# A change to a kernel

A Trainium2 kernel in raw Bass. Each change is traced through the code before it is run; then its result is given, and at the end why.

## The inputs

From the reference program:

~~~python
D_MODEL = 1024
BATCH = 1
SEQ = 256
DEPTH = 2
D_MIX = D_MODEL
GROUP_W = D_MIX // 4
ROPE_THETA = 500000.0
NORM_EPS = 1e-6
Q_BLOCK = 128
NEG = -1e30
FORCE = 1e4
F32 = jnp.float32
MLA_HEADS = 4
MLA_NOPE = 64
MLA_ROPE = 32
MLA_V = GROUP_W // MLA_HEADS
MLA_Q_RANK = 192
MLA_KV_RANK = 128
NSA_HEADS = 4
NSA_HD = GROUP_W // NSA_HEADS
NSA_ROT = NSA_HD // 4
CMP_STRIDE = 16
CMP_LEN = 2 * CMP_STRIDE
SEL_LEN = 64
SEL_TOPN = 16
WINDOW = 512
LRU_W = GROUP_W
LRU_BLOCKS = 4
LRU_BW = LRU_W // LRU_BLOCKS
LRU_C = 8.0
CONV_W = 4
SSD_HEADS = 4
SSD_HD = GROUP_W // SSD_HEADS
SSD_GROUPS = 2
SSD_STATE = 128
SSD_CHUNK = 128
SSD_DI = SSD_HEADS * SSD_HD
SSD_XBC = SSD_DI + 2 * SSD_GROUPS * SSD_STATE
MLA_COLS = MLA_Q_RANK + MLA_KV_RANK + MLA_ROPE
NSA_COLS = NSA_HEADS * NSA_HD + 6 * NSA_HD + 3 * NSA_HEADS
LRU_COLS = 2 * LRU_W
SSD_COLS = SSD_DI + SSD_XBC + SSD_HEADS
IN_COLS = MLA_COLS + NSA_COLS + LRU_COLS + SSD_COLS
D_FF = 3584
N_EXPERTS = 8
TOP_K = 2
~~~

The reference program's inputs, by name, type and shape:

~~~text
x: float32 [1, 256, 1024]
positions: int32 [256]
norm_mix: float32 [2, 1024]
w_in: float32 [2, 1024, 2544]
mla_q_norm: float32 [2, 192]
mla_w_uq: float32 [2, 192, 384]
mla_kv_norm: float32 [2, 128]
mla_w_ukv: float32 [2, 128, 512]
nsa_cmp_pe: float32 [2, 2, 32, 64]
nsa_w_cmp: float32 [2, 2, 2048, 64]
lru_conv_w: float32 [2, 4, 256]
lru_conv_b: float32 [2, 256]
lru_w_gate: float32 [2, 2, 4, 64, 64]
lru_b_gate: float32 [2, 2, 256]
lru_lambda: float32 [2, 256]
ssd_conv_w: float32 [2, 4, 768]
ssd_conv_b: float32 [2, 768]
ssd_dt_bias: float32 [2, 4]
ssd_a_log: float32 [2, 4]
ssd_d: float32 [2, 4]
group_norm: float32 [2, 4, 256]
w_out: float32 [2, 1024, 1024]
norm_ffn: float32 [2, 1024]
ffn_w_gate: float32 [1, 1024, 3584]
ffn_w_up: float32 [1, 1024, 3584]
ffn_w_down: float32 [1, 3584, 1024]
moe_router: float32 [1, 1024, 8]
moe_w_gate: float32 [1, 8, 1024, 3584]
moe_w_up: float32 [1, 8, 1024, 3584]
moe_w_down: float32 [1, 8, 3584, 1024]
norm_final: float32 [1024]
~~~

## The kernel

This version passes the check below. Parts that the changes do not touch are left out, as marked.

~~~python
from contextlib import ExitStack
import numpy as np
import concourse.bass as bass
from concourse import mybir
F32 = mybir.dt.float32
F32R = mybir.dt.float32r
I32 = mybir.dt.int32
U32 = mybir.dt.uint32
BF16 = mybir.dt.bfloat16
ALU = mybir.AluOpType
ACT = mybir.ActivationFunctionType
AX = mybir.AxisListType
P = 128
# ... lines 14 to 18 left out
HD, NROT, NH = 64, 16, 4
CSTRIDE, CLEN = 16, 32
SSD_H, SSD_G = 4, 2
GW = 256
RING = 7
SLOT = 2048
FC = 512
SPLIT = 3
W_OUT_ORDER = (2, 0, 3, 1)
def trunk(nc, x, positions, norm_mix, w_in, mla_q_norm, mla_w_uq, mla_kv_norm, mla_w_ukv, nsa_cmp_pe,
# ... lines 29 to 32 left out
    S = x.shape[1]
    L = norm_mix.shape[0]
    TB = S // P
    KT = D // P
    FF = ffn_w_gate.shape[2]
    NCH = FF // FC
    FT = FC // P
    NE = moe_w_gate.shape[1]
    NC = S // CSTRIDE - 1
# ... lines 42 to 59 left out
    with ctx:
# ... lines 61 to 68 left out
        ones = sb("ones", [P, P])
# ... lines 70 to 73 left out
        kcT = sb("kcT", [P, NC])
        vc = sb("vc", [P, HD])
# ... lines 76 to 81 left out
        w_cmp = sb("w_cmp", [P, CLEN, HD])
        pe_row = sb("pe_row", [CLEN, L, P])
        pe_t = sb("pe_t", [P, L, CLEN])
# ... lines 85 to 104 left out
        flag = sb("flag", [P, 1])
# ... lines 106 to 120 left out
        xbc = work[:, 3 * (3 + S):9 * (3 + S)].rearrange("p (i t) -> p i t", i=6)[:, :, 0:S]
        yd = work[:, 0:TB * GW].rearrange("p (t c) -> p t c", t=TB)
        xraw = take(6, 3 + S)
# ... lines 124 to 158 left out
        cin = slot1[:, 0:CLEN * NC].rearrange("p (j n) -> p j n", j=CLEN)
        xtok, xdt, dec1 = (slot1[:, CLEN * NC + i * TB * GW:CLEN * NC + (i + 1) * TB * GW] for i in range(3))
        xtok, xdt = (v.rearrange("p (t c) -> p t c", t=TB) for v in (xtok, xdt))
# ... lines 162 to 186 left out
        oa = take(TB, GW)
# ... lines 188 to 196 left out
        lt1, lt2 = (hn[:, 1, i * 2 * S:(i + 1) * 2 * S].rearrange("p (i t) -> p i t", i=2) for i in range(2))
        lrstd = lt2[:, 0, :]
        la, ld, lb, lgate = (hT[:, 2 * i:2 * i + 2, :] for i in range(4))
# ... lines 200 to 247 left out
        for_act, act_took = sem("for_act"), sem("act_took")
        lam_args, lam_logs, half_b_ready = sem("lam_args"), sem("lam_logs"), sem("half_b_ready")
        rope_args, trig_ready = sem("rope_args"), sem("trig_ready")
        ms_ready, rstd_ready = sem("ms_ready"), sem("rstd_ready")
# ... lines 252 to 254 left out
        qk_roped, nsa_roped, cin_ready, gate_th = sem("qk_roped"), sem("nsa_roped"), sem("cin_ready"), sem("gate_th")
        cmp_ready, rows_ready, masked = sem("cmp_ready"), sem("rows_ready"), sem("masked")
        o_ready, yn_ready, yT_ready = sem("o_ready"), sem("yn_ready"), sem("yT_ready")
        lru_conv, ssd_conv = sem("lru_conv"), sem("ssd_conv")
        lru_vec, lru_act, ssd_vec, ssd_act = sem("lru_vec"), sem("lru_act"), sem("ssd_vec"), sem("ssd_act")
# ... lines 260 to 323 left out
        mark = {}
        block = ctx.enter_context(nc.Block())
        @block.tensor
        def _(pe):
            gave, given, used_banks = [0, 0], [0, 0], [0, 0]
# ... lines 329 to 332 left out
            def bank(pool):
                k = 4 * pool + used_banks[pool] % 4
                used_banks[pool] += 1
                claim(k)
                return banks[k]
# ... lines 338 to 342 left out
            def give(mm, who, b):
                given[who] += 1
                s = (for_dve, for_act)[who]
                mm.then_inc(s, 1)
                taken(who, b, s, given[who])
# ... lines 348 to 380 left out
            def ffn(n, base, x_hi, x_lo, u0, s0, more=None):
# ... lines 382 to 393 left out
                def down(c, h):
                    if h == 0:
                        pe.wait_ge(hidT_lo_ready, s0 + n * (c + 1))
                    last = c == NCH - 1 and h == 1
# ... lines 398 to 443 left out
            for l in range(L):
# ... lines 445 to 447 left out
                def by_token(p, n, between=None):
                    b = [bank(1), bank(1)]
                    for h in range(2):
                        if h == 1 and between is not None:
                            between()
                        for low in (False, True):
                            w = parts_of(p, p, h, low).rearrange("p (k n) -> p k n", k=4)
                            for tb in range(TB):
                                t = slice(tb * P, (tb + 1) * P)
                                for k in range(4):
                                    mm = products3(b[tb][:, 0:n], hT_hi[:, 4 * h + k, t], hT_lo[:, 4 * h + k, t],
                                                   w[:, k, 0:n], h == 0 and k == 0, h == 1 and k == 3, low)
                                if h == 1 and low and tb == 0:
# ... lines 461 to 467 stand in the diff
                            pe.wait_ge(hT_lo_ready, 8 * l + 2 * h + 2)
                        for low in (False, True):
                            w = parts_of(p, p, h, low).rearrange("p (k n) -> p k n", k=4)
                            for i in range(4):
                                o = b[i][:, 0:S]
                                for k in range(4):
                                    start, stop = h == 0 and k == 0, h == 1 and k == 3
                                    if z and i >= 2:
                                        t = slice((i - 2) * P, (i - 1) * P)
                                        mm = products3(o, hT_hi[:, 4 * h + k, t], hT_lo[:, 4 * h + k, t],
                                                       w[:, k, GW:2 * GW], start, stop, low)
                                        continue
                                    wk = w[:, k, i * P:(i + 1) * P]
                                    mm = pe.matmul(o, wk, hT_hi[:, 4 * h + k, :],
                                                   start=start and not low, stop=stop and low)
                                    if not low:
# ... lines 484 to 489 stand in the diff
                                given_by_unit(p + 2, who, b[3])
                            if after is not None and (h, low) in after:
                                after[h, low]()
                def turn_latents():
                    pe.wait_ge(cn_ready, l + 1)
                    b = bank(0)
# ... lines 496 to 499 left out
                    give(mm, 0, b)
                    b = bank(0)
# ... lines 502 to 540 left out
                def turn_qk():
                    pe.wait_ge(qk_roped, l + 1)
                    for src in (qtok, kcat):
                        for hp in range(2):
                            b = bank(0)
                            for i in range(2):
                                for tb in range(TB):
                                    mm = pe.transpose(b[0:QK, (2 * i + tb) * P:(2 * i + tb + 1) * P],
                                                      src[:, tb, 2 * hp + i, :], ident[:, :])
                            give(mm, 1, b)
                    mark["qk", l] = gave[1]
                def scores(n):
                    br, tb = AJ[n]
                    t0, t1 = tb * P, (tb + 1) * P
# ... lines 555 to 561 stand in the diff
                    for g in range(4 // per):
                        b = bank(0)
                        pe.matmul(b[:, 0:per * nk].rearrange("p (h k) -> p h k", h=per), ident_b[:, :], bias,
                                  start=True, stop=False)
                        for i in range(per):
                            h = g * per + i
                            q, k = {"mla": (qT[0:QK, h, t0:t1], kT[0:QK, h, 0:nk]),
                                    "cmp": (nqT[0:HD, h, t0:t1], kcT[0:HD, :]),
                                    "sel": (nqT[0:HD, h, t0:t1], ksT[0:HD, 0:nk]),
                                    "win": (nqT[0:HD, h, t0:t1], kwT[0:HD, 0:nk])}[br]
                            mm = pe.matmul(b[:, i * nk:(i + 1) * nk], q, k, start=False, stop=(i == per - 1))
                        give(mm, 1, b)
                    mark["scores", l, n] = gave[1]
                def turn_probs(n, pool=1):
                    br, tb = AJ[n]
                    pe.wait_ge(act_took, mark["scores", l, n])
                    nb = 1 if br == "cmp" else tb + 1
                    if br == "cmp":
                        pe.wait_ge(masked, 2 * l + tb + 1)
                    rows = NC if br == "cmp" else P
                    for g in range(nb):
                        b = bank(pool)
                        for i in range(4):
                            h, kb = divmod(4 * g + i, nb)
                            mm = pe.transpose(b[0:rows, i * P:(i + 1) * P],
                                              prob[:, n % 2, h, kb * P:kb * P + rows], ident[:, :])
                        give(mm, 1, b)
                    mark["probT", l, n] = gave[1]
# ... lines 590 to 596 stand in the diff
                    for h in range(4):
                        for kb in range(nb):
                            i = h * nb + kb
                            rows = NC if br == "cmp" else P
                            v = {"mla": vtok[:, kb, h, :], "cmp": vc[0:NC, :],
                                 "sel": utok[:, kb, KV0 + 3 * HD:KV0 + 4 * HD],
                                 "win": utok[:, kb, KV0 + 5 * HD:KV0 + 6 * HD]}[br]
                            mm = pe.matmul(b[:, h * HD:(h + 1) * HD], probT[0:rows, n % 2, i * P:(i + 1) * P], v,
# ... lines 605 to 624 stand in the diff
                    for g in range(2):
                        b = bank(1)
                        for i in range(2):
                            mm = pe.matmul(b[:, i * S:(i + 1) * S], lru_w[:, l, g, i, :], xb[:, i, :], start=True,
                                           stop=True)
                        give(mm, 1, b)
                    mark["lgate", l] = gave[1]
                def ssd_sums():
                    pe.wait_ge(ssd_act, 2 * l + 2)
                    b = bank(0)
                    for tb in range(TB):
                        for i in range(2):
                            mm = pe.transpose(b[:, tb * GW + i * P:tb * GW + (i + 1) * P],
                                              xbc[:, i, tb * P:(tb + 1) * P], ident[:, :])
                    give(mm, 0, b)
                    pe.wait_ge(ssd_vec, 4 * l + 2)
                    b = bank(0)
                    pe.matmul(b[:, 0:SSD_H], upper[:, :], dts[:, 5, 0, :], start=True, stop=True)
                    pe.matmul(b[:, SSD_H:2 * SSD_H], ones[:, :], dts[:, 5, 0, :], start=True, stop=False)
                    give(pe.matmul(b[:, SSD_H:2 * SSD_H], upper[:, :], dts[:, 5, 1, :], start=False, stop=True), 0, b)
                    for hp in range(2):
                        b = bank(1)
                        for i in range(2):
                            h = 2 * hp + i
                            da = [dts[:, 5, tb, h:h + 1].broadcast_to([P, P]) for tb in range(TB)]
                            pe.matmul(b[:, i * S:i * S + P], da[0], upper[:, :], start=True, stop=True)
                            pe.matmul(b[:, i * S + P:(i + 1) * S], da[0], ones[:, :], start=True, stop=False)
                            mm = pe.matmul(b[:, i * S + P:(i + 1) * S], da[1], upper[:, :], start=False, stop=True)
                        give(mm, 1, b)
                    mark["dec", l] = gave[1]
                def ssd_cb():
                    for sb_ in range(TB):
                        b = bank(0)
                        n = S - sb_ * P
                        for g in range(SSD_G):
                            mm = pe.matmul(b[:, g * n:(g + 1) * n], xbc[:, 2 + g, sb_ * P:(sb_ + 1) * P],
                                           xbc[:, 4 + g, sb_ * P:S], start=True, stop=True)
                        give(mm, 0, b)
# ... lines 663 to 673 left out
                def lru_square():
                    pe.wait_ge(lru_act, 5 * l + 4)
                    b = bank(0)
                    for i in range(2):
                        mm = pe.matmul(b[:, 0:S], ones[:, :], lt1[:, i, :], start=(i == 0), stop=(i == 1))
                    give(mm, 0, b)
# ... lines 680 to 688 left out
                def project_output(i):
# ... lines 690 to 693 left out
                    last = i == 3
                    order = [(tb, low) for tb in range(TB) for low in (False, True)] if last else \
                        [(tb, low) for low in (False, True) for tb in range(TB)]
                    for tb, low in order:
                        w = parts_of(p, p, i, low).rearrange("p (k n) -> p k n", k=2)
                        for half in range(2):
                            for k in range(2):
                                kk, t = 2 * W_OUT_ORDER[i] + k, slice(tb * P, (tb + 1) * P)
                                mm = products3(banks[4 + 2 * tb + half][:, :], yT_hi[:, kk, t], yT_lo[:, kk, t],
                                               w[:, k, half * 512:(half + 1) * 512], i == 0 and k == 0,
                                               last and k == 1, low)
                        if last and low and tb == 0:
                            mm.then_inc(proj_done, 1)
                    mm.then_inc(units_used, 1)
                by_channel(p, 0, 0, first=True)
                by_token(p + 2, UA)
                mark["ua", l] = gave[1]
                lru_gates()
                by_token(p + 4, UB + SSD_H, between=turn_latents)
# ... lines 713 to 737 stand in the diff
                        project_output(0)
                products(6)
                turn_probs(7, 0)
                turn_output(2)
# ... lines 742 to 747 left out
                pe.wait_ge(act_took, gave[1])
                pe.wait_ge(dve_took, gave[0])
# ... lines 750 to 831 left out
        def _(sp):
# ... lines 833 to 850 left out
            def first_loads(l, wg, wu, wd):
                for at in range(3):
                    wait_free(BASE_FFN[l] + at)
                    if at == 0:
                        sp.wait_ge(dve_took, mark["pv", l, 1])
                    if at == 1:
                        sp.wait_ge(ssd_vec, 4 * l + 4)
                    if at == 2:
                        sp.wait_ge(act_took, mark["probT", l, len(AJ) - 1])
                        out_load(l, 3)
                        sp.wait_ge(dve_took, mark["pv", l, len(AJ) - 1])
# ... lines 862 to 865 left out
            def ffn_load(wg, wu, wd, at, p):
                (w, c), h = FFN_ORDER[at // 2], at % 2
                if w == "down":
                    r0 = c * FC + h * 256
                    dst, src = slot_r(p), wd[r0:r0 + 256, :]
                else:
                    dst = slot_k(p)
                    src = (wg if w == "gate" else wu)[h * 512:(h + 1) * 512, c * FC:(c + 1) * FC]
                sp.dma_start(dst, src.rearrange("(k p) n -> p k n", p=P)).then_inc(slot_full[p % RING], 16)
# ... lines 875 to 883 left out
            def rows(name, src, n, cols=P):
                r0 = PR[name]
                sp.dma_start(prow[r0:r0 + n, :, 0:cols], src).then_inc(prow_in, 16)
# ... lines 887 to 925 left out
        def _(pool):
            chain = [0]
            def link(ins):
                chain[0] += 1
                ins.then_inc(pool_chain, 1)
                pool.wait_ge(pool_chain, chain[0])
            pool.dma_start(pos_i[:, :], positions.rearrange("(t p) -> p t", p=P),
                           allow_slow_non_contiguous=True).then_inc(pos_in, 16)
            def mixer_weights(l):
                pool.dma_start(w_uq[:, :, :], mla_w_uq[l].rearrange("(i p) n -> p i n", p=96)).then_inc(mixw_in, 16)
                pool.dma_start(w_ukv[:, :], mla_w_ukv[l]).then_inc(mixw_in, 16)
                for i in range(2):
                    pool.dma_start(w_cmp[i * HD:(i + 1) * HD, :, :],
                                   nsa_w_cmp[l, i].rearrange("(j d) e -> d j e", d=HD)).then_inc(mixw_in, 16)
# ... lines 940 to 965 left out
            def roots(c0, n):
# ... lines 967 to 969 left out
                pool.tensor_tensor(rstd[:, c0:c0 + n], stat[:, c0:c0 + n], minus_half[:, 0:n], ALU.pow)\
                    .then_inc(rstd_ready, 1)
            for l in range(L):
# ... lines 973 to 975 left out
                if l == 0:
                    for i, src in enumerate((ssd_dt_bias, ssd_a_log, ssd_d)):
                        pool.dma_start(ssd_par[:, :, i, :], src[:, :].partition_broadcast(P)).then_inc(misc_in, 16)
# ... lines 979 to 985 left out
                if l == 0:
# ... lines 987 to 990 left out
                    pool.wait_ge(*filled_by[0][mark["cmp", 0] - 1][:2])
# ... lines 992 to 1024 left out
        def _(act):
            chain = [0]
            took = [0]
            def link(ins):
                chain[0] += 1
                ins.then_inc(act_chain, 1)
                act.wait_ge(act_chain, chain[0])
            def filled():
                s, value, b = filled_by[1][took[0]]
                act.wait_ge(s, value)
                took[0] += 1
                return b
# ... lines 1037 to 1045 left out
            def split(p, dmas=1, n=512):
                fills[p % RING] += 16 * dmas
                act.wait_ge(slot_full[p % RING], fills[p % RING])
                if p >= SPLIT:
                    act.wait_ge(units_used, used_before(p))
                dst = w_hi[:, split_slot(p), :].rearrange("p (k n) -> p k n", k=4)
                act.activation(dst[:, :, 0:n], slot_k(p)[:, :, 0:n], ACT.Copy).then_inc(hi_ready, 1)
            def split_input(norm):
                for g in range(4):
                    act.wait_ge(dve_took, mark["turned", norm, g])
# ... lines 1056 to 1059 left out
                def split(at):
                    i = (base + at) % RING
                    landed[i] += 16
                    if at < ahead:
                        return
                    act.wait_ge(slot_full[i], fill0 + (filled0[i] + landed[i]))
                    act.wait_ge(units_used, u0 + (at - SPLIT + 1))
                    act.activation(w_hi[:, (base + at) % SPLIT, :], ring[:, i, :], ACT.Copy).then_inc(hi_ready, 1)
# ... lines 1068 to 1091 left out
            for l in range(L):
# ... lines 1093 to 1100 left out
                if l == 0:
                    for tb in range(TB):
                        act.wait_ge(rstd_ready, tb + 1)
# ... lines 1104 to 1120 left out
                def keep_tokens(unit, n):
                    for tb in range(TB):
                        b = filled()
                        act.activation(utok[:, tb, unit * UA:unit * UA + n], b[:, 0:n], ACT.Copy)\
                            .then_inc(act_took, 1)
                    act.wait_ge(act_took, took[0])
# ... lines 1127 to 1133 left out
                for g in range(2):
# ... lines 1135 to 1138 left out
                    e.then_inc(act_took, 1)
                act.wait_ge(lru_vec, 5 * l + 1)
                act.activation(lgate[:, :, :], lgate[:, :, :], ACT.Tanh, scale=float(np.sqrt(2 / np.pi)))\
                    .then_inc(lru_act, 1)
                split(p + 6)
                act.wait_ge(lru_vec, 5 * l + 2)
                act.activation(lt2[:, :, :], la[:, :, :], ACT.Tanh, scale=0.5)
                act.activation(ld[:, :, :], la[:, :, :], ACT.Exp).then_inc(lru_act, 1)
# ... lines 1147 to 1154 left out
                for tb in range(TB):
# ... lines 1156 to 1158 left out
                    act.activation(qtok[:, tb, :, :], b[:, 0:MLA_H * QK].rearrange("p (h d) -> p h d", h=MLA_H),
                                   ACT.Copy).then_inc(act_took, 1)
                    v = filled()[:, :].rearrange("p (h d) -> p h d", h=MLA_H)
                    act.activation(kcat[:, tb, :, 0:NOPE], v[:, :, 0:NOPE], ACT.Copy)
                    act.activation(vtok[:, tb, :, :], v[:, :, NOPE:], ACT.Copy).then_inc(act_took, 1)
# ... lines 1164 to 1167 left out
                for hp in range(2):
                    b = filled()
                    act.activation(nqT[0:HD, 2 * hp:2 * hp + 2, :],
                                   b[0:HD, :].rearrange("p (h t) -> p h t", h=2), ACT.Copy, scale=HD ** -0.5)\
                        .then_inc(act_took, 1)
                b = filled()
                act.activation(kvcT[:, :], b[:, 0:S], ACT.Copy)
                act.activation(ksT[0:HD, :], b[0:HD, S:2 * S], ACT.Copy).then_inc(act_took, 1)
                b = filled()
                act.activation(kwT[0:HD, :], b[0:HD, 0:S], ACT.Copy).then_inc(act_took, 1)
                for i in range(4):
                    b = filled()
                    act.activation(xraw[:, i, 3:3 + S], b[:, 0:S], ACT.Copy).then_inc(act_took, 1)
                act.wait_ge(lru_vec, 5 * l + 3)
                act.activation(lb[:, :, :], lb[:, :, :], ACT.Sqrt).then_inc(lru_act, 1)
                for dst, scale in ((qT, QK ** -0.5), (kT, 1.0)):
                    for hp in range(2):
                        b = filled()
                        act.activation(dst[0:QK, 2 * hp:2 * hp + 2, :],
                                       b[0:QK, :].rearrange("p (h t) -> p h t", h=2), ACT.Copy, scale=scale)\
                            .then_inc(act_took, 1)
                def exps(n):
# ... lines 1190 to 1193 left out
                    for g in range(4 // per):
# ... lines 1195 to 1199 left out
                        e.then_inc(act_took, 1)
                def turned_probs(n):
# ... lines 1202 to 1204 left out
                    if n >= 2:
                        act.wait_ge(*filled_by[0][mark["pv", l, n - 2] - 1][:2])
                    rows = NC if br == "cmp" else P
                    for i in range(1 if br == "cmp" else tb + 1):
                        b = filled()
                        act.activation(probT[0:rows, n % 2, i * 512:(i + 1) * 512], b[0:rows, :], ACT.Copy)\
                            .then_inc(act_took, 1)
                def split_output(i):
                    q = W_OUT_ORDER[i]
                    if q == 2:
                        act.wait_ge(yT_ready, l + 1)
                    else:
                        act.wait_ge(dve_took, mark["yT", l, 2 if q == 3 else q])
                    act.activation(yT_hi[:, 2 * q:2 * q + 2, :], yT[:, 2 * q:2 * q + 2, :], ACT.Copy)\
                        .then_inc(yT_hi_ready, 1)
                exps(0)
                for i in range(2):
                    b = filled()
                    act.activation(xraw[:, 4 + i, 3:3 + S], b[:, 0:S], ACT.Copy).then_inc(act_took, 1)
# ... lines 1224 to 1243 stand in the diff
                            for i in range(2):
                                h = 2 * hp + i
                                act.activation(dec0[:, h, :], b[:, i * S:(i + 1) * S], ACT.Exp,
                                               bias=nacs[:, 0, h:h + 1])
# ... lines 1248 to 1266 stand in the diff
                act.wait_ge(o_ready, l + 1)
                for tb in range(TB):
                    mean_square(5 * l + 3, 2 + tb, ob[:, tb, :], GW, junk[:, 0, :])
                split(p + 13)
                split_output(3)
# ... lines 1272 to 1286 left out
            def weighted_output(u0, jobs_before):
                act.wait_ge(units_used, u0)
                act.wait_ge(to_ready, jobs_before + 1)
                for half in range(2):
                    act.activation(ysb[:, half * 512:(half + 1) * 512], banks[4 + half][:, :], ACT.Copy,
                                   scale=slot_w[:, 0:1]).then_inc(y_ready, 1)
# ... lines 1293 to 1322 left out
        def _(dve):
            chain = [0]
            took = [0]
            def link(ins):
                chain[0] += 1
                ins.then_inc(dve_chain, 1)
                dve.wait_ge(dve_chain, chain[0])
            counts = {}
            def signal(ins, name, s):
                counts[name] = counts.get(name, TB if name == "hn" else 0) + 1
                ins.then_inc(s, 1)
                dve.wait_ge(s, counts[name])
            def filled():
                s, value, b = filled_by[0][took[0]]
                dve.wait_ge(s, value)
                took[0] += 1
                return b
            def take_bank(ins):
                ins.then_inc(dve_took, 1)
                dve.wait_ge(dve_took, took[0])
# ... lines 1343 to 1348 left out
            def rope_start():
# ... lines 1350 to 1358 left out
                for i in range(2):
# ... lines 1360 to 1362 left out
                    src = ang
                    for part in PARTS:
# ... lines 1365 to 1367 left out
                        src = rr
# ... lines 1369 to 1380 left out
            def normed(l2, turn_set):
                for tb in range(TB if l2 else 0):
                    dve.wait_ge(rstd_ready, 8 * (l2 // 2) + 6 * (l2 % 2) + tb + 1)
# ... lines 1384 to 1408 left out
            def split(p, n=512):
                dve.wait_ge(hi_ready, p + 1)
                hi = w_hi[:, split_slot(p), :].bitcast(F32).rearrange("p (k n) -> p k n", k=4)
                dst = w_lo[:, split_slot(p), :].rearrange("p (k n) -> p k n", k=4)
                dve.tensor_tensor(dst[:, :, 0:n], slot_k(p)[:, :, 0:n], hi[:, :, 0:n], ALU.subtract)\
                    .then_inc(lo_ready, 1)
            def add_sums(tb):
                for half in range(2):
                    r = xres[:, tb, half * 512:(half + 1) * 512]
                    ins = dve.tensor_tensor(r, r, banks[4 + 2 * tb + half][:, :], ALU.add)
# ... lines 1419 to 1423 left out
                def split(at):
                    if at < ahead:
                        return
                    dve.wait_ge(hi_ready, u0 + (at + 1))
                    v = (base + at) % SPLIT
                    dve.tensor_tensor(w_lo[:, v, :], ring[:, (base + at) % RING, :], w_hi[:, v, :].bitcast(F32),
                                      ALU.subtract).then_inc(lo_ready, 1)
# ... lines 1431 to 1463 left out
            for l in range(L):
# ... lines 1465 to 1493 left out
                def conv(dst, raw, w, bias_, n, lo, hi):
                    for i in range(lo, hi):
                        link(dve.tensor_scalar(dst[:, i, :], raw[:, i, 0:S], pcol(l, w, i), pcol(l, bias_, i),
                                               ALU.mult, ALU.add))
                        for t in range(1, 4):
                            ins = dve.scalar_tensor_tensor(out=dst[:, i, :], in0=raw[:, i, t:t + S],
                                                           scalar=pcol(l, w, n * t + i), in1=dst[:, i, :],
                                                           op0=ALU.mult, op1=ALU.add)
                            if not (t == 3 and i == hi - 1):
                                link(ins)
                    return ins
# ... lines 1505 to 1518 left out
                signal(dve.tensor_tensor(lgate[:, :, :], lgate[:, :, :], g, ALU.mult), "lru_vec", lru_vec)
                split(p + 5, UB + SSD_H)
                dve.wait_ge(act_took, mark["ua", l])
                dve.wait_ge(rstd_ready, 8 * l + 3)
# ... lines 1523 to 1532 left out
                dve.wait_ge(act_took, mark["lgate", l])
# ... lines 1534 to 1549 left out
                dve.wait_ge(act_took, mark["u", l])
# ... lines 1551 to 1560 left out
                dve.wait_ge(lru_act, 5 * l + 2)
# ... lines 1562 to 1564 left out
                link(dve.tensor_scalar(lt2[:, :, :], lb[:, :, :], -0.5, 1.0, ALU.mult, ALU.add))
                signal(dve.scalar_tensor_tensor(out=lb[:, :, :], in0=lb[:, :, :], scalar=0.0,
                                                in1=ld[:, :, :], op0=ALU.max, op1=ALU.mult),
                       "lru_vec", lru_vec)
                split(p + 8)
                link(dve.scalar_tensor_tensor(out=lt1[:, :, :], in0=lth[:, 2:4, :], scalar=1.0, in1=xb[:, :, :],
                                              op0=ALU.add, op1=ALU.mult))
                dve.wait_ge(act_took, mark["qkv", l])
                sh = [P, TB, MLA_H, ROPE // 2]
                v = qtok[:, :, :, NOPE:QK]
                link(rope((v[:, :, :, 0:16], v[:, :, :, 16:32]), trig[:, 1, :, :].unsqueeze(2).broadcast_to(sh),
                          trig[:, 0, :, :].unsqueeze(2).broadcast_to(sh), sh))
# ... lines 1577 to 1586 stand in the diff
                    per = 4 if br == "cmp" else 512 // nk
                    gs = 4 // per
                    for g in range(gs):
                        s_, v_, b = filled_by[1][mark["scores", l, n] - gs + g]
# ... lines 1591 to 1595 left out
                def mask_cmp(n):
                    tb = AJ[n][1]
                    dve.wait_ge(act_took, mark["scores", l, n])
# ... lines 1599 to 1601 left out
                def outputs(n):
                    br, tb = AJ[n]
                    dve.wait_ge(act_took, mark["scores", l, n])
# ... lines 1605 to 1614 left out
                    if br in ("win", "cmp"):
                        ins = dve.tensor_tensor(ob[:, tb, :], ob[:, tb, :], ot[:, :], ALU.add)
# ... lines 1617 to 1620 left out
                def scaled(i, src, c0):
                    for tb in range(TB):
                        ins = dve.tensor_scalar(yn[:, i, tb, :], src[:, tb, :], rstd[:, c0 + tb:c0 + tb + 1], None,
                                                ALU.mult)
                        if tb == 0:
                            link(ins)
                        else:
                            signal(ins, "yn", yn_ready)
                def turned_output(grp):
                    b = filled()
                    gain = par[:, l, PR["grp"] + 2 * grp:PR["grp"] + 2 * grp + 2].unsqueeze(2)\
                        .broadcast_to([P, 2, S])
                    take_bank(dve.tensor_tensor(yT[:, 2 * grp:2 * grp + 2, :],
                                                b[:, :].rearrange("p (k t) -> p k t", k=2), gain, ALU.mult))
                def split_output(i):
                    dve.wait_ge(yT_hi_ready, 4 * l + i + 1)
                    q = W_OUT_ORDER[i]
                    dve.tensor_tensor(yT_lo[:, 2 * q:2 * q + 2, :], yT[:, 2 * q:2 * q + 2, :],
# ... lines 1639 to 1653 stand in the diff
                dve.wait_ge(lam_logs, 3)
                link(dve.scalar_tensor_tensor(out=dts[:, 4, :, :], in0=dts[:, 0, :, :], scalar=0.0,
                                              in1=dts[:, 3, :, :], op0=ALU.max, op1=ALU.add))
# ... lines 1657 to 1694 stand in the diff
                        signal(dve.tensor_copy(flag[:, 0:1], ones[:, 0:1]), "ssd_vec", ssd_vec)
                        for tb in range(TB):
# ... lines 1697 to 1702 stand in the diff
                            ins = dve.scalar_tensor_tensor(out=yT[:, 4 + i, :], in0=lgate[:, i, :],
                                                           scalar=pcol(l, "grp", 4 + i), in1=lrstd[:, :],
                                                           op0=ALU.mult, op1=ALU.mult)
                            if i == 0:
# ... lines 1707 to 1713 stand in the diff
                            link(dve.scalar_tensor_tensor(out=d, in0=d, scalar=1.0, in1=tri, op0=ALU.min, op1=ALU.mult))
                        for d, w in ((dec0, S), (dec1, P)):
                            b = filled()
                            for g_ in range(SSD_G):
                                v = d[:, 2 * g_:2 * g_ + 2, :]
                                sc = b[:, g_ * w:(g_ + 1) * w].unsqueeze(1).broadcast_to([P, 2, w])
                                ins = dve.tensor_tensor(v, v, sc, ALU.mult)
                                if g_ == 0:
# ... lines 1722 to 1740 stand in the diff
                outputs(6)
                split(p + 11)
                split_output(1)
                dve.wait_ge(rstd_ready, 8 * l + 5)
                scaled(2, yd, 4 * (5 * l + 2))
# ... lines 1746 to 1748 left out
                split_output(2)
                dve.wait_ge(rstd_ready, 8 * l + 6)
                scaled(1, ob, 4 * (5 * l + 3) + 2)
# ... lines 1752 to 1824 left out
            def gathered(jobs_before):
                dve.wait_ge(xg_done, jobs_before + 1)
                for i in range(2):
                    gain = par[:, 1, PR["ffn"] + 4 * i:PR["ffn"] + 4 * i + 4].unsqueeze(2).broadcast_to([P, 4, P])
                    ins = dve.tensor_tensor(xg[:, 4 * i:4 * i + 4, :],
# ... lines 1830 to 1864 left out
            def add_combined(tb, b0, blocks_before):
                dve.wait_ge(comb_done, blocks_before + 1)
                for half in range(2):
                    r = xres[:, tb, half * 512:(half + 1) * 512]
                    ins = dve.tensor_tensor(r, r, banks[b0 + half][:, :], ALU.add)
# ... lines 1870 to 1903 left out
            for tb in range(TB):
                dve.wait_ge(rstd_ready, 8 * L + tb + 1)
# ... lines 1906 to 1924 left out
~~~

## The check

Each version is built for the chip and then run in the instruction-level simulator with its race detector on. The run must end, and the outputs must be finite and agree with the reference within bounds. A version can fail by a data race, a semaphore race, a deadlock, NaN or inf, wrong values, a read of memory that it has not written, or a refusal by the build. The simulator fills memory that was never written with NaN and refuses most reads of bytes that still belong to an earlier tile.

## Change 1, to the kernel above

~~~diff
--- before.py
+++ after.py
@@ -461,7 +461,7 @@
                                     give(mm, 1, b[0])
                         mm.then_inc(units_used, 1)
                     given_by_unit(p + 2, 1, b[1])
-                def by_channel(p, pool, who, z=False, first=False, after=None):
+                def by_channel(p, pool, who, z=False, first=False, after=None, between=None):
                     b = [bank(pool) for _ in range(4)]
                     for h in range(2):
                         if first:
@@ -484,6 +484,8 @@
                                         pe.matmul(o, wk, hT_lo[:, 4 * h + k, :], start=False, stop=False)
                                 if h == 1 and low and i < 3:
                                     give(mm, who, b[i])
+                                if h == 1 and between is not None:
+                                    between(4 * low + i)
                             if low:
                                 mm.then_inc(units_used, 1)
                             if h == 1 and low:
@@ -555,7 +557,7 @@
                     nk = NC if br == "cmp" else t1
                     pe.wait_ge(act_took, mark["qk", l])
                     if br == "cmp":
-                        pe.wait_ge(cmp_ready, 2 * l + 1)
+                        pe.wait_ge(cmp_ready, l + 1)
                     per = 4 if br == "cmp" else 512 // nk
                     bias = (cmbias[:, tb, :] if br == "cmp" else cbias[:, P - tb * P:2 * P]).unsqueeze(1)\
                         .broadcast_to([P, per, nk])
@@ -590,7 +592,7 @@
                 def products(n):
                     br, tb = AJ[n]
                     if br == "cmp":
-                        pe.wait_ge(cmp_ready, 2 * l + 2)
+                        pe.wait_ge(cmp_ready, l + 1)
                     pe.wait_ge(act_took, mark["probT", l, n])
                     b = bank(0)
                     nb = 1 if br == "cmp" else tb + 1
@@ -605,20 +607,20 @@
                                            start=(kb == 0), stop=(kb == nb - 1))
                     give(mm, 0, b)
                     mark["pv", l, n] = gave[0]
-                def compressed_keys():
-                    pe.wait_ge(cin_ready, l + 1)
-                    b = bank(0)
-                    for j in range(CLEN):
-                        mm = pe.matmul(b[0:HD, 0:NC], w_cmp[0:HD, j, :], cin[0:HD, j, :], start=(j == 0),
-                                       stop=(j == CLEN - 1))
-                    give(mm, 0, b)
-                def compressed_values():
-                    b = bank(0)
-                    for j in range(CLEN):
-                        mm = pe.matmul(b[0:NC, 0:HD], cin[HD:P, j, :], w_cmp[HD:P, j, :], start=(j == 0),
-                                       stop=(j == CLEN - 1))
-                    give(mm, 0, b)
-                    mark["cmp", l] = gave[0]
+                def compress(eighth):
+                    if eighth == 0:
+                        pe.wait_ge(cin_ready, l + 1)
+                        compressed[:] = [bank(0), bank(0)]
+                    keys, values = compressed
+                    for j in range(4 * eighth, 4 * eighth + 4):
+                        last = j == CLEN - 1
+                        mk = pe.matmul(keys[0:HD, 0:NC], w_cmp[0:HD, j, :], cin[0:HD, j, :], start=(j == 0), stop=last)
+                        mv = pe.matmul(values[0:NC, 0:HD], cin[HD:P, j, :], w_cmp[HD:P, j, :], start=(j == 0),
+                                       stop=last)
+                    if eighth == 7:
+                        give(mk, 0, keys)
+                        give(mv, 0, values)
+                        mark["cmp", l] = gave[0]
                 def lru_gates():
                     pe.wait_ge(lru_conv, l + 1)
                     pe.wait_ge(misc_in, 16 * N_MISC)
@@ -713,25 +715,23 @@
                 mark["u", l] = gave[1]
                 by_channel(p + 6, 0, 1, after={(0, True): up_project, (1, False): turn_nsa})
                 mark["xraw", l] = gave[1]
-                by_channel(p + 8, 1, 1, z=True, after={(0, False): turn_qk, (1, False): lambda: scores(0)})
+                compressed = []
+                by_channel(p + 8, 1, 1, z=True, after={(0, False): turn_qk, (1, False): lambda: scores(0)},
+                           between=compress)
                 mark["z", l] = gave[1]
                 p += 10
                 for n in range(1, len(AJ)):
                     scores(n)
                     if n >= 2:
                         products(n - 2)
-                    if n == 1:
-                        compressed_keys()
                     turn_probs(n - 1, 0 if n == 7 else 1)
                     if n == 2:
-                        compressed_values()
+                        lru_square()
                     if n == 3:
-                        lru_square()
+                        ssd_sums()
                     if n == 4:
-                        ssd_sums()
+                        ssd_cb()
                     if n == 5:
-                        ssd_cb()
-                    if n == 6:
                         ssd_products()
                     if n == 7:
                         turn_output(0)
@@ -1224,20 +1224,19 @@
                 for tb in range(TB):
                     b = filled()
                     act.activation(zs[:, tb, :], b[:, 0:GW], ACT.Copy).then_inc(act_took, 1)
+                act.wait_ge(lru_vec, 5 * l + 4)
+                act.activation(lt1[:, :, :], lgate[:, :, :], ACT.Square, scale=GW ** -0.5).then_inc(lru_act, 1)
                 for n in range(1, len(AJ)):
                     exps(n)
                     turned_probs(n - 1)
                     if n == 1:
-                        act.wait_ge(lru_vec, 5 * l + 4)
-                        act.activation(lt1[:, :, :], lgate[:, :, :], ACT.Square, scale=GW ** -0.5).then_inc(lru_act, 1)
-                    if n == 2:
                         act.wait_ge(ssd_conv, l + 1)
                         act.activation(xbc[:, :, :], xbc[:, :, :], ACT.Silu)
                         act.activation(zs[:, :, :], zs[:, :, :], ACT.Silu).then_inc(ssd_act, 1)
-                    if n == 3:
+                    if n == 2:
                         act.wait_ge(lru_vec, 5 * l + 5)
                         act.activation(lrstd[:, :], lrstd[:, :], ACT.Sqrt).then_inc(lru_act, 1)
-                    if n == 4:
+                    if n == 3:
                         act.wait_ge(ssd_vec, 4 * l + 3)
                         for hp in range(2):
                             b = filled()
@@ -1248,19 +1247,20 @@
                                 e = act.activation(dec1[:, h, :], b[:, i * S + P:(i + 1) * S], ACT.Exp,
                                                    bias=nacs[:, 1, h:h + 1])
                             e.then_inc(act_took, 1)
+                    if n == 4:
                         act.wait_ge(dve_took, mark["pv", l, 1])
                         for tb in range(TB):
                             mean_square(5 * l + 3, tb, oa[:, tb, :], GW, junk[:, 0, :])
-                    if n == 5:
                         split_output(0)
                         split(p + 10)
+                    if n == 5:
+                        split(p + 11)
                     if n == 6:
-                        split(p + 11)
-                    if n == 7:
-                        split_output(1)
                         act.wait_ge(ssd_vec, 4 * l + 4)
                         for tb in range(TB):
                             mean_square(5 * l + 2, tb, yd[:, tb, :], GW, junk[:, 1, :])
+                    if n == 7:
+                        split_output(1)
                 turned_probs(7)
                 split(p + 12)
                 split_output(2)
@@ -1577,10 +1577,26 @@
                 kpe = utok[:, :, QR + KVR:QR + KVR + ROPE].unsqueeze(2).broadcast_to([P, TB, MLA_H, ROPE])
                 signal(dve.tensor_copy(kcat[:, :, :, NOPE:QK], kpe), "qk_roped", qk_roped)
                 split(p + 9)
+                dve.wait_ge(act_took, mark["nsa", l])
+                for i in range(2):
+                    src = kvcT[:, 16 * i:16 * i + 16 * NC].rearrange("p (n j) -> p j n", j=16)
+                    pos = pe_t[:, l, 16 * i:16 * i + 16].unsqueeze(2).broadcast_to([P, 16, NC])
+                    ins = dve.tensor_tensor(cin[:, 16 * i:16 * i + 16, :], src, pos, ALU.add)
+                    if i == 0:
+                        link(ins)
+                    else:
+                        signal(ins, "cin", cin_ready)
                 link(dve.scalar_tensor_tensor(out=lgate[:, :, :], in0=lgate[:, :, :], scalar=1.0, in1=g,
                                               op0=ALU.add, op1=ALU.mult))
+                dve.wait_ge(lru_act, 5 * l + 3)
+                link(dve.scalar_tensor_tensor(out=lb[:, :, :], in0=lb[:, :, :], scalar=0.5, in1=lt1[:, :, :],
+                                              op0=ALU.mult, op1=ALU.mult))
+                for i in range(2):
+                    link(dve.tensor_tensor_scan(la[:, i, :], lt2[:, i, :], lb[:, i, :], 0.0, ALU.mult, ALU.add))
+                signal(dve.scalar_tensor_tensor(out=lgate[:, :, :], in0=lgate[:, :, :], scalar=0.5, in1=la[:, :, :],
+                                                op0=ALU.mult, op1=ALU.mult), "lru_vec", lru_vec)
                 dve.wait_ge(act_took, mark["xraw", l])
-                link(conv(xbc, xraw, "scw", "scb", 6, 0, 2))
+                link(conv(xbc, xraw, "scw", "scb", 6, 0, 3))
                 def score_rows(n):
                     br, tb = AJ[n]
                     nk = NC if br == "cmp" else (tb + 1) * P
@@ -1639,15 +1655,7 @@
                                       yT_hi[:, 2 * q:2 * q + 2, :].bitcast(F32), ALU.subtract)\
                         .then_inc(yT_lo_ready, 1)
                 score_rows(0)
-                dve.wait_ge(act_took, mark["nsa", l])
-                for i in range(2):
-                    src = kvcT[:, 16 * i:16 * i + 16 * NC].rearrange("p (n j) -> p j n", j=16)
-                    pos = pe_t[:, l, 16 * i:16 * i + 16].unsqueeze(2).broadcast_to([P, 16, NC])
-                    ins = dve.tensor_tensor(cin[:, 16 * i:16 * i + 16, :], src, pos, ALU.add)
-                    if i == 0:
-                        link(ins)
-                    else:
-                        signal(ins, "cin", cin_ready)
+                link(conv(xbc, xraw, "scw", "scb", 6, 3, 4))
                 dve.wait_ge(gate_th, l + 1)
                 link(dve.tensor_scalar(gates[:, :, :], gates[:, :, :], 0.5, 0.5, ALU.mult, ALU.add))
                 dve.wait_ge(ssd_act, 2 * l + 1)
@@ -1657,38 +1665,27 @@
                 signal(dve.scalar_tensor_tensor(out=dts[:, 5, :, :], in0=dts[:, 4, :, :], scalar=-1.0,
                                                 in1=neg_a[:, l:l + 1, :].broadcast_to([P, TB, SSD_H]),
                                                 op0=ALU.mult, op1=ALU.mult), "ssd_vec", ssd_vec)
+                b = filled()
+                take_bank(dve.tensor_copy(kcT[0:HD, :], b[0:HD, 0:NC]))
+                b = filled()
+                take_bank(dve.tensor_copy(vc[0:NC, :], b[0:NC, 0:HD]))
+                signal(dve.tensor_copy(flag[:, 0:1], ones[:, 0:1]), "cmp", cmp_ready)
                 for n in range(1, len(AJ)):
                     score_rows(n)
                     if n == 7:
                         mask_cmp(6)
                     if n == 1:
-                        dve.wait_ge(lru_act, 5 * l + 3)
-                        link(dve.scalar_tensor_tensor(out=lb[:, :, :], in0=lb[:, :, :], scalar=0.5, in1=lt1[:, :, :],
-                                                      op0=ALU.mult, op1=ALU.mult))
-                        for i in range(2):
-                            link(dve.tensor_tensor_scan(la[:, i, :], lt2[:, i, :], lb[:, i, :], 0.0, ALU.mult, ALU.add))
-                        signal(dve.scalar_tensor_tensor(out=lgate[:, :, :], in0=lgate[:, :, :], scalar=0.5,
-                                                        in1=la[:, :, :], op0=ALU.mult, op1=ALU.mult),
-                               "lru_vec", lru_vec)
-                        link(conv(xbc, xraw, "scw", "scb", 6, 2, 4))
-                        b = filled()
-                        take_bank(dve.tensor_copy(kcT[0:HD, :], b[0:HD, 0:NC]))
-                        signal(dve.tensor_copy(flag[:, 0:1], ones[:, 0:1]), "cmp", cmp_ready)
+                        dve.wait_ge(act_took, mark["z", l])
+                        signal(conv(xbc, xraw, "scw", "scb", 6, 4, 6), "ssd_conv", ssd_conv)
                     if n >= 2:
                         outputs(n - 2)
                     if n == 2:
-                        dve.wait_ge(act_took, mark["z", l])
-                        signal(conv(xbc, xraw, "scw", "scb", 6, 4, 6), "ssd_conv", ssd_conv)
-                        b = filled()
-                        take_bank(dve.tensor_copy(vc[0:NC, :], b[0:NC, 0:HD]))
-                        signal(dve.tensor_copy(flag[:, 0:1], ones[:, 0:1]), "cmp", cmp_ready)
-                    if n == 3:
                         b = filled()
                         take_bank(dve.tensor_scalar(lrstd[:, :], b[:, 0:S], EPS, None, ALU.add))
                         signal(dve.tensor_copy(flag[:, 0:1], ones[:, 0:1]), "lru_vec", lru_vec)
-                    if n == 4:
-                        b_x, b = filled(), None
-                        take_bank(dve.tensor_copy(xtok[:, :, :], b_x[:, :].rearrange("p (t c) -> p t c", t=TB)))
+                    if n == 3:
+                        b = filled()
+                        take_bank(dve.tensor_copy(xtok[:, :, :], b[:, :].rearrange("p (t c) -> p t c", t=TB)))
                         b = filled()
                         take_bank(dve.tensor_scalar(nacs[:, :, :], b[:, 0:TB * SSD_H].rearrange("p (t h) -> p t h", t=TB),
                                                     -1.0, None, ALU.mult))
@@ -1697,6 +1694,7 @@
                             link(dve.tensor_tensor(xdt[:, tb, :].rearrange("p (h d) -> p h d", h=SSD_H),
                                                    xtok[:, tb, :].rearrange("p (h d) -> p h d", h=SSD_H),
                                                    dts[:, 4, tb, :].unsqueeze(2).broadcast_to([P, SSD_H, HD]), ALU.mult))
+                    if n == 4:
                         dve.wait_ge(lru_act, 5 * l + 5)
                         link(dve.reciprocal(lrstd[:, :], lrstd[:, :]))
                         for i in range(2):
@@ -1707,7 +1705,6 @@
                                 link(ins)
                             else:
                                 signal(ins, "yT", yT_ready)
-                    if n == 5:
                         dve.wait_ge(act_took, mark["dec", l])
                         tri = upper[:, :].unsqueeze(1).broadcast_to([P, SSD_H, P])
                         for d in (dec0[:, :, 0:P], dec1[:, :, :]):
@@ -1722,19 +1719,20 @@
                                     link(ins)
                             take_bank(ins)
                         signal(dve.tensor_copy(flag[:, 0:1], ones[:, 0:1]), "dec", dec_ready)
-                    if n == 6:
-                        split_output(0)
+                    if n == 5:
                         for tb in range(TB):
                             link(dve.tensor_tensor(yd[:, tb, :].rearrange("p (h d) -> p h d", h=SSD_H),
                                                    xtok[:, tb, :].rearrange("p (h d) -> p h d", h=SSD_H),
                                                    ssd_par[:, l, 2, :].unsqueeze(2).broadcast_to([P, SSD_H, HD]), ALU.mult))
-                        dve.wait_ge(rstd_ready, 8 * l + 4)
-                        scaled(0, oa, 4 * (5 * l + 3))
-                        split(p + 10)
                         for tb in range(TB):
                             b = filled()
                             take_bank(dve.tensor_tensor(yd[:, tb, :], yd[:, tb, :], b[:, 0:GW], ALU.add))
                         signal(dve.tensor_tensor(yd[:, :, :], yd[:, :, :], zs[:, :, :], ALU.mult), "ssd_vec", ssd_vec)
+                    if n == 6:
+                        split_output(0)
+                        split(p + 10)
+                        dve.wait_ge(rstd_ready, 8 * l + 4)
+                        scaled(0, oa, 4 * (5 * l + 3))
                     if n == 7:
                         turned_output(0)
                 mask_cmp(7)
~~~

### Trace

1. The diff, hunk by hunk:
- `by_channel` gains `between`, called with `4 * low + i` when `h == 1`.
- `scores` and `products` for "cmp" wait `cmp_ready` at `l + 1`, not `2 * l + 1` and `2 * l + 2`.
- `compressed_keys` and `compressed_values` become `compress(eighth)`, with two pool-0 banks held together.
- The PE schedule moves `lru_square`, `ssd_sums`, `ssd_cb` and `ssd_products` to n = 2, 3, 4, 5.
- ACT: the `lt1` square goes before the loop; Silu goes to n=1, `lrstd` Sqrt to 2, `dec0`/`dec1` Exp to 3, `split_output(0)` and `split(p + 10)` to 4, `split(p + 11)` to 5, the `yd` mean square to 6.
- DVE: `cin` and the LRU scan move before the `xraw` wait; conv becomes rows 0-2, 3, then 4-5; `kcT` and `vc` are taken before the loop with one `cmp_ready`; the later blocks move one n earlier.

2. Indices of `between`. In the low-False pass i = 0..3 gives eighths 0..3; in the low-True pass 4..7. The `continue` under `z and i >= 2` belongs to the k loop, so the call still runs for i = 2 and 3. Eighth 0 does j = 0..3 with `start` at j=0; eighth 3 does 12..15; eighth 7 does 28..31 with `stop` at 31. All 32 terms are summed once. `mk` and `mv` are local, so `mm.then_inc(units_used, 1)` still lands on the projection's matmul. `compressed = []` precedes the call, and `compressed[:] =` mutates that list.

3. Can an open accumulation be disturbed? `turn_qk` takes four pool-0 banks at (0, False). Eighth 0 then takes the first two again, through `claim`. `scores(0)` runs between eighths 3 and 4 and takes a third bank. The z products sit in pool 1. The Trainium skill's PSUM page says `first_mm` clears only its own bank's bits over the quadrants written. Keys and values have separate banks, so neither start clears the other, and their row tiles (0-63 and 64-127) write different banks.

4. Can eighth 0 hang? It waits `cin_ready` at l+1. DVE reaches it after `qk_roped`, `split(p + 9)` and `mark["nsa", l]`. ACT's nsa copies precede its xraw copies, and `turn_nsa` is issued inside `by_channel(p + 6)`, all before this unit. The `claim` needs ACT's qT copies, which follow Sqrt of `lb`; that waits `lru_vec` at 5l+3, signalled before the DVE's qkv wait. No step needs eighth 0 itself.

5. `cin` is written while `by_channel(p + 8)` still runs. `slot1` is sized 480 + 3*512 = 2016 of 2048. `first_loads` holds unit `at == 1` for `ssd_vec`, which fits FFN base 14 at l=0 and ring slot 15 % 7 = 1, where p + 8 also lands. Does the PE read it? Its printed operand is `parts_of(...)`, while `split` copies raw weights into `w_hi` and `w_lo`. ACT's read ended before `hi_ready`; the DVE's own `split(p + 8)` is earlier in its queue, with waited links between. The body of `parts_of` is left out.

6. LRU counters. DVE signals 5l+3 (`lb`), 5l+4 (scan), 5l+5 (`lrstd` at n=2). ACT signals 3 (Sqrt `lb`), 4 (square, before the loop), 5 (Sqrt `lrstd`, n=2). The scan's waits moved with it: `lru_act` 5l+3 needs ACT's xraw copies, whose PE work is in `by_channel(p + 6)`. ACT overwrites `lt1` only after 5l+4, past the DVE's read. `lrstd` overlays `lt2`, read by the scan, which is linked.

7. Does the DVE's order of banks match the PE's? PE gives to who 0: keys, values; n=2 pv0, square; n=3 pv1, x, sums; n=4 pv2, cb, cb; n=5 pv3, two y banks; n=6 pv4; n=7 pv5, turned output. DVE takes: `kcT`, `vc`; n=2 `outputs(0)`, `lrstd`; n=3 `outputs(1)`, `xtok`, `nacs`; n=4 `outputs(2)`, two for dec; n=5 `outputs(3)`, two for `yd`; then `outputs(4)`, `outputs(5)` and `turned_output(0)`. The body of `ssd_products` is left out, but the DVE loop takes two as before. The sequences coincide.

8. ACT's order: qk four, scores 0, then z banks 0..3 as two xraw and two zs. `ssd_sums` gives its dec pair after `turn_probs(2)`; ACT takes it at n=3 after `turned_probs(2)`. They agree.

9. Cross waits. At n=1 ACT's Silu waits `ssd_conv`, signalled by DVE n=1 after `mark["z", l]`, met by zs before the loop. PE n=3 needs `ssd_act`, from ACT n=1. ACT n=3 needs `ssd_vec` 4l+3, DVE n=3. DVE n=4 needs `lru_act` 5l+5 (ACT n=2) and `mark["dec", l]` (ACT n=3). ACT n=4 needs `yT_ready`, DVE n=4, signalled before its dec wait. ACT n=6 needs `ssd_vec` 4l+4, DVE n=5. No wait points to a later stage.

10. Bank reuse in pool 0: k, v, s0, s1a, s1b. The last reclaims k, so PE n=1 waits for `kcT`, which DVE takes before n=1. Later `cb0` reclaims x and `cb1` reclaims sums (DVE n=3); pv3 reclaims `cb0` (DVE n=4). Each is already released by independent work.

11. `cmp_ready` now rises once per layer, after both `kcT` and `vc` are waited on through `take_bank`. l=0 waits 1 and l=1 waits 2. `mark["cmp", 0]` names the values' fill, issued after the keys' last matmul, so Pool's reload of `w_cmp` remains behind both.

12. Conv aliasing. Row i of `xbc` begins at row 3+i of `work`; where `take` places `xraw` is left out. Row order stays ascending, rows 0-2 follow `mark["xraw", l]`, and rows 4-5 follow `mark["z", l]`. The new hazard is that row 2 is written before `score_rows(0)`, whose wait had implied `turn_qk` was finished. An earlier tenant of that row would be exposed, but no printed line puts one there. The same holds for `yd` one stage earlier.

13. Output path: `ms_ready` order stays oa, yd, ob, so `rstd_ready` 8l+4, 5, 6 still match. `yT_hi` order is 0, 1, 2, 3, and splits p+10, p+11, p+12 keep their sequence.

14. Weighing: counters, bank order and waits close on the printed lines. The riskiest new access is `cin` in `slot1` during p+8, closed by `split(p + 8)` standing before it in the DVE queue, with waited links between. The early `xbc` row 2 leaves some doubt through the hidden layout. The forecast is a pass.

Verdict before the run: it passes the check (chance of passing: 80 in 100).

### Result

The version passed the check. It also gave the right result on a Trainium2 chip.

## Why change 1 passed

A near version deadlocked:

~~~text
DeadlockException: Deadlock detected!
simulate(): machine quiescent with 29 timeline(s) still parked — deadlock:
  core 0 I-5580: parked on SemWait { wait: SyncWait { sync_type: semaphore, id: 121, ant_name: Some("dve_took"), wait_mode: sem_ge_imm, wait_value: Some(16), wait_reg: None }, receive_overhead_ns: 0 }
  core 0 I-6480: parked on SemWait { wait: SyncWait { sync_type: semaphore, id: 129, ant_name: Some("ms_ready"), wait_mode: sem_ge_imm, wait_value: Some(8), wait_reg: None }, receive_overhead_ns: 35 }
[cut]
~~~

From that version to this one:

~~~diff
--- before.py
+++ after.py
@@ -1666,4 +1666,9 @@
                                                 in1=neg_a[:, l:l + 1, :].broadcast_to([P, TB, SSD_H]),
                                                 op0=ALU.mult, op1=ALU.mult), "ssd_vec", ssd_vec)
+                b = filled()
+                take_bank(dve.tensor_copy(kcT[0:HD, :], b[0:HD, 0:NC]))
+                b = filled()
+                take_bank(dve.tensor_copy(vc[0:NC, :], b[0:NC, 0:HD]))
+                signal(dve.tensor_copy(flag[:, 0:1], ones[:, 0:1]), "cmp", cmp_ready)
                 for n in range(1, len(AJ)):
                     score_rows(n)
@@ -1671,9 +1676,4 @@
                         mask_cmp(6)
                     if n == 1:
-                        b = filled()
-                        take_bank(dve.tensor_copy(kcT[0:HD, :], b[0:HD, 0:NC]))
-                        b = filled()
-                        take_bank(dve.tensor_copy(vc[0:NC, :], b[0:NC, 0:HD]))
-                        signal(dve.tensor_copy(flag[:, 0:1], ones[:, 0:1]), "cmp", cmp_ready)
                         dve.wait_ge(act_took, mark["z", l])
                         signal(conv(xbc, xraw, "scw", "scb", 6, 4, 6), "ssd_conv", ssd_conv)
~~~

The easiest place to break is the keys' bank. `bank(pool)` cycles through four banks per pool. `turn_qk` takes all four of pool 0, then `compressed[:] = [bank(0), bank(0)]` takes the first and second. `scores(0)` takes the third; `scores(1)`, on the second token block (the list `AJ` is left out) with `nk` 256 and `per` 2, takes the fourth and then the first again. Its second group therefore needs the vector engine to have emptied `keys`.

This version does so before the loop: `take_bank(dve.tensor_copy(kcT[0:HD, :], b[0:HD, 0:NC]))` and the `vc` copy precede `score_rows(1)`. Their input needs only `compress(7)`, issued inside `by_channel(p + 8, ...)`, before `scores(1)`.

In the near version both copies stood under `if n == 1:`, after `score_rows(n)`. `score_rows(1)` needs both groups of `scores(1)`; the second group needs the bank that only the later `kcT` copy frees. Each waits for the other. I-5580, parked on `dve_took` at 16, is likely the sync engine's wait for `mark["pv", l, 1]` in `first_loads`, downstream of the pair; the `ms_ready` wait at 8 is likely downstream too. The message names no pair.

The starting kernel took the keys' bank in `compressed_keys()`, after `scores(1)`, so its copy could follow `score_rows(1)`. The deciding rule comes from the code: four banks per pool, in-order queues.

The trace in hindsight. The forecast was right. Step 10 decided it: "The last reclaims k, so PE n=1 waits for `kcT`, which DVE takes before n=1" is exactly the dependency whose reversal hung the near version. One phrase is false: step 1 says of the vector engine that "the later blocks move one n earlier", but the block that signals `yT_ready` stays at n = 4, and `split_output(0)`, `split(p + 10)` and `scaled(0, ...)` stay at n = 6; step 9 places `yT_ready` correctly, so nothing rests on it. Recounted: 480 + 3 * 512 = 2016, eighths 0 to 7 cover j = 0 to 31, and the reuse of the x, sums and first `cb` banks holds with token blocks alternating. Steps 5, 7 and 12 rested partly on left-out lines (`parts_of`, `ssd_products`, where `take` places `xraw`). The run, and the right result on the chip, show no failure from these. Step 14 named `cin` the riskiest access, while the bank order of step 10 was the tighter place.

To carry over. When a change makes an engine hold PSUM banks of a rotating pool earlier, count forward to the request that reuses each bank, and check that the consumer empties it before it waits for what that request produces.
